# A change to a kernel

A Trainium2 kernel in raw Bass. Each change is traced through the code before it is run; then its result is given, and at the end why.

## The inputs

From the reference program:

~~~python
D_MODEL = 1024
BATCH = 1
SEQ = 128
DEPTH = 1
DEC_BATCH = 1
DEC_SEQ = 256
PAST_LEN = 128
GRID_W = 64
N_HEADS_A = 8
HEAD_DIM_A = 64
D_ATT = N_HEADS_A * HEAD_DIM_A
KH_MAX = 8
KW = 16
Q_BLOCK = 128
D_RNN = 512
N_RG_BLOCKS = 8
RG_BLOCK = D_RNN // N_RG_BLOCKS
CONV_W = 4
CONV_PAD = (2, 1)
RG_C = 8.0
N_EXPERTS = 64
TOP_K = 8
N_GROUPS = 8
TOPK_GROUP = 4
D_EXPERT = 256
D_SHARED = 256
ROUTED_SCALE = 2.5
N_MOD = 6
EPS = 1e-6
NEG = -1e30
D_IN = 3 * D_ATT + 2 * D_RNN + 2 * D_MODEL
SPLITS = (D_ATT, 2 * D_ATT, 3 * D_ATT, 3 * D_ATT + D_RNN, 3 * D_ATT + 2 * D_RNN, 3 * D_ATT + 2 * D_RNN + D_MODEL)
kernel_name = "hybrid_natten_rglru_moe_diffusion_step"
~~~

The reference program's inputs, by name, type and shape:

~~~text
x_prompt: float32 [1, 128, 1024]
x_sample: float32 [1, 256, 1024]
cache_k: float32 [1, 1, 128, 8, 64]
cache_v: float32 [1, 1, 128, 8, 64]
state_h_fwd: float32 [1, 1, 512]
state_h_bwd: float32 [1, 1, 512]
c: float32 [1, 1024]
c_ctx: float32 [1024]
norm1_g: float32 [1, 1024]
norm2_g: float32 [1, 1024]
final_g: float32 [1024]
w_ada: float32 [1, 1024, 6144]
b_ada: float32 [1, 6144]
w_in: float32 [1, 1024, 4608]
rpb: float32 [1, 8, 15, 31]
conv_w: float32 [1, 4, 512]
conv_b: float32 [1, 512]
rg_wa: float32 [1, 2, 8, 64, 64]
rg_ba: float32 [1, 2, 512]
rg_wx: float32 [1, 2, 8, 64, 64]
rg_bx: float32 [1, 2, 512]
rg_lam: float32 [1, 2, 512]
w_pa: float32 [1, 512, 1024]
w_pb: float32 [1, 512, 1024]
w_out: float32 [1, 1024, 1024]
w_router: float32 [1, 1024, 64]
b_router: float32 [1, 64]
w_gate_e: float32 [1, 64, 1024, 256]
w_up_e: float32 [1, 64, 1024, 256]
w_down_e: float32 [1, 64, 256, 1024]
w_gate_s: float32 [1, 1024, 256]
w_up_s: float32 [1, 1024, 256]
w_down_s: float32 [1, 256, 1024]
~~~

## The kernel

This version passes the check below. Parts that the changes do not touch are left out, as marked.

~~~python
from contextlib import ExitStack
import concourse.bass as bass
from concourse import mybir
F32 = mybir.dt.float32
BF16 = mybir.dt.bfloat16
I32 = mybir.dt.int32
F32R = mybir.dt.float32r
ALU = mybir.AluOpType
ACT = mybir.ActivationFunctionType
AX = mybir.AxisListType.X
P = 128
D = 1024
KD = D // P
NCTX, NLAT = 128, 256
NTOK = NCTX + NLAT
TT = NTOK // P
# ... lines 17 to 29 left out
CAP = P
HALF = P // 2
ORDER0, ORDER = "HHHHLLLLLL", "HLLHLHLLHL"
NGRP, EPG, BPG = 4, 16, 10
NPASS_BLK = NGRP * BPG
MAXPASS = 4
RING = 5
UN = BPG
NK = 3
NBLK = NPASS_BLK * MAXPASS
NSIDE = 2 * NPASS_BLK
# ... lines 41 to 47 stand in the diff
TABLES = 3 + 7
RC = 387
LAT0 = 131
NTAB = NBLK + 4
NVEC = 52
LOWEST = -3.0e38
CH = 256
# ... lines 55 to 60 left out
def hybrid_step(nc, x_prompt, x_sample, cache_k, cache_v, state_f, state_b, c, c_ctx,
# ... lines 62 to 66 left out
    with ctx:
# ... lines 68 to 70 left out
        def at(name, shape, kb, dt=F32):
            return nc.alloc_sbuf_tensor_at(name, shape, dt, offset=int(base + kb * KB))
        def sem(name):
            return ctx.enter_context(nc.semaphore(name))
        bank = [ctx.enter_context(nc.psum_tensor(f"bank{i}", [P, 512], F32)) for i in range(8)]
        x_sb = at("x_sb", [P, TT, D], 0)
        gate_ffn = at("gate_ffn", [P, 2, D], 24)
        final_g_sb = at("final_g_sb", [P, D], 32)
# ... lines 79 to 123 left out
        slot_gate = little("slot_gate", [P, UN])
        rank_of = little("rank_of", [P, 4, P])
        EX = 44
# ... lines 127 to 138 left out
        xhat = at("xhat", [P, TT, D], EX + 60)
# ... lines 140 to 153 left out
        gate_mix = at("gate_mix", [P, 2, D], 12)
# ... lines 155 to 166 left out
        m_late = at("m_late", [P, D], 28)
        m_row = [at(f"m_row{i}", [P, D], EX + 155.5 + 4 * i) for i in range(2)]
# ... lines 169 to 172 left out
        xg = [at(f"xg{i}", [P, D], 12 + 4 * i) for i in range(2)]
# ... lines 174 to 180 left out
        xhat2 = at("xhat2", [P, TT, D], EX + 150.5)
        h2_row = at("h2_row", [P, TT, D], EX + 150.5)
        shared_sb = at("shared_sb", [P, D], EX + 56)
        x_t = at("x_t", [P, KD * CAP], EX + 108)
        zeros = at("zeros", [P, D], EX + 108)
        a_sh = at("a_sh", [P, TT, 2 * CAP], EX + 112)
        y_sb = [at(f"y_sb{i}", [P, D], EX + 116 + 4 * i) for i in range(2)]
# ... lines 188 to 240 left out
        limit[0] = EX + 163.5
        seq_expert = little("seq_expert", [1, MAXPASS * NE], I32)
        ffn = [at(f"ffn{t}", [P, D], EX + 4 * t) for t in range(TT)]
        ffn_b = [at(f"ffn_b{t}", [P, D], EX + 12 + 4 * t) for t in range(TT)]
        squared = [at(f"squared{t}", [P, D], EX + 24 + 4 * t) for t in range(TT)]
        place_r = at("place_r", [P, NTOK], EX + 112, F32R)
# ... lines 247 to 254 stand in the diff
        y_dram = nc.dram_tensor("y_dram", (2 * NTOK, D), F32, kind="Internal").ap()
        in_order = (6, 7, 0, 1, 8, 9, 2, 3, 4, 5) + tuple(range(10, 18))
        pair = lambda j: [("ada", 8 + 2 * j), ("ada", 9 + 2 * j)]
        chunks = [("ada", i) for i in range(8)] + [("in", j) for j in in_order[:4]] + pair(0) + [("in", j) for j in in_order[4:6]]
        for j in range(1, 8):
            chunks += [("in", in_order[5 + j])] + pair(j)
# ... lines 261 to 270 left out
        number = {c: n for n, c in enumerate(chunks)}
        project_of = [(j, m) for j in in_order for m in range({4: 1, 5: TT}.get(j, 2))]
        VALUE_BANK = (2, 3, 1)
        through = {j: n + 1 for n, (j, m) in enumerate(project_of)}
# ... lines 275 to 277 left out
        splits = [n for n, (kind, i) in enumerate(chunks) if kind != "ada" and (kind, i) != ("in", in_order[0])]
        split_no = {n: j for j, n in enumerate(splits)}
        arrival, so_far = [], [0] * (SLOTS + 2)
        for n, (kind, i) in enumerate(chunks):
            so_far[slot[n]] += 16
            arrival.append(so_far[slot[n]])
        S = {n: sem(n) for n in """added cond_loaded vec_loaded cache_loaded bias_loaded block_loaded
# ... lines 285 to 294 left out
            gates_made sides_mm sides_evac picks_made sorted_mm gu_used dn_used b_zero
            sh_mm sh_silu sh_act sh_at_mm sh_at shd_mm shd_evac shared_loaded early_mm
            dve_step pool_turn sp_turn num_step onehot_ready idx_mm idx_ready xgt_mm x_first x_second silu_done act_ready
            at_mm a_ready y_ready x2_ready y_done out_stored late_row dn_half y_half y_low place_made place_mm place_out""".split()}
        chunk_loaded = [sem(f"chunk_loaded{i}") for i in range(SLOTS + 2)]
        gathered = [sem(f"gathered{i}") for i in range(2)]
        rows_loaded = [sem(f"rows_loaded{t}") for t in range(TT)]
# ... lines 302 to 306 left out
            def go(ins):
                count[0] += 1
                ins.then_inc(s, 1)
                eng.wait_ge(s, count[0])
# ... lines 311 to 313 left out
        def experts_of(order):
# ... lines 315 to 318 left out
            assert n == EPG
            return blocks
        turns = {True: experts_of(ORDER0), False: experts_of(ORDER)}
# ... lines 322 to 330 left out
        first_half = (("router_loaded", 16), ("shared_loaded", 48), ("bias_loaded", 32))
# ... lines 332 to 334 left out
        SLOT0 = [x % RING for x in range(EPG)]
        heavy_slot, light_slots = 3, (1, 2, 4, 0)
        SLOT, lights = [], 0
        for x in range(EPG):
# ... lines 339 to 345 left out
        def earlier(x, first):
            if first:
                return max((y for y in range(x) if SLOT0[y] == SLOT0[x]), default=None)
            return max(y for y in range(-EPG, x) if SLOT[y % EPG] == SLOT[x])
# ... lines 350 to 354 left out
        for x in range(EPG):
            assert earlier(x, False) >= 0 or earlier(x, False) + EPG >= max(y for y in range(EPG) if SLOT0[y] == SLOT[x])
        assert not {SLOT[x] for x in turns[False][-1]} & {1, 2}
        assert [SLOT0[x] for x in turns[False][-1]] == [SLOT[x] for x in turns[False][-1]]
        assert max(PLACED) < UN - 2
        assert {SLOT[x] for x in turns[False][UN - 3]} == {1, 2}
        assert not {SLOT[x] for u in (UN - 2, UN - 1) for x in turns[False][u]} & {1, 2}
        def placed_in(last):
            return ENDING if last else PLACED
        def is_placed(u, first, last=False):
            return not first and u % UN in placed_in(last and u >= 0)
        def scatters_ahead(b, u, last=False):
            back = 1 if u < 0 else 0
            here = placed_in(last and not back)
# ... lines 369 to 374 stand in the diff
            return slice(0, P) if len(order_x) == 1 else slice(HALF * order_x.index(x), HALF * order_x.index(x) + HALF)
        def split_high(act, n):
            j = split_no[n]
            act.wait_ge(chunk_loaded[slot[n]], arrival[n])
            if j >= HIGHS:
                act.wait_ge(S[used[splits[j - HIGHS]][0]], used[splits[j - HIGHS]][1])
# ... lines 381 to 392 left out
        def half_rows(h):
            return slice(DH * (h % 2), DH * (h % 2) + DH)
# ... lines 395 to 397 left out
        def _(sp):
            def load_weights(n):
                kind, i = chunks[n]
                dst, loaded = chunk_raw[slot[n]], chunk_loaded[slot[n]]
                if before_in_slot[n] is not None:
                    sp.wait_ge(S[used[before_in_slot[n]][0]], used[before_in_slot[n]][1])
                cols = slice(i * CH, (i + 1) * CH)
                by_k = dst[:, :].rearrange("p (k n) -> p k n", k=KD)
                if kind == "ada" and i < 8:
                    a, c = divmod(i, 4)
                    sp.dma_start(dst[:, :].rearrange("p (k n) -> p k n", k=2),
                                 w_ada[0].rearrange("(p k) n -> p k n", k=KD)[:, 2 * c:2 * c + 2, D * MODS[a]:D * MODS[a] + D]).then_inc(loaded, 16)
                elif kind == "ada":
                    a, h, r = i // 4, i // 2 % 2, i % 2
                    at_c = D * MODS[a] + 512 * h
                    sp.dma_start(dst[:, :].rearrange("p (k n) -> p k n", k=NQ),
                                 w_ada[0].rearrange("(p k) n -> p k n", k=KD)[:, NQ * r:NQ * r + NQ, at_c:at_c + 512]).then_inc(loaded, 16)
                elif kind == "in" and i in (4, 5):
                    at_c = 2 * DATT
                    sp.dma_start(dst[:, :].rearrange("p (k n) -> p k n", k=4),
                                 w_in[0].rearrange("(p k) n -> p k n", k=KD)[:, 4 * (i - 4):4 * (i - 4) + 4, at_c:at_c + DATT]).then_inc(loaded, 16)
                elif kind == "in":
                    sp.dma_start(by_k, w_in[0].rearrange("(p k) n -> p k n", k=KD)[:, :, cols]).then_inc(loaded, 16)
                elif kind in ("pa", "pb"):
                    w = w_pa if kind == "pa" else w_pb
                    sp.dma_start(dst[:, :].rearrange("p (k n) -> p k n", k=4),
                                 w[0].rearrange("(k p) n -> p k n", p=P)[:, :, 512 * i:512 * i + 512]).then_inc(loaded, 16)
                else:
                    at_k, at_c = 4 * (i % 2), 512 * (i // 2)
                    sp.dma_start(dst[:, :].rearrange("p (k n) -> p k n", k=4),
                                 w_out[0].rearrange("(k p) n -> p k n", p=P)[:, at_k:at_k + 4, at_c:at_c + 512]).then_inc(loaded, 16)
            for t in range(TT):
                src = x_prompt[0] if t == 0 else x_sample[0, (t - 1) * P:t * P, :]
                sp.dma_start(x_sb[:, t, :], src).then_inc(rows_loaded[t], 16)
            for n in range(len(chunks)):
                load_weights(n)
            def load_gu(x, group, e):
                k, y = slot_of(x, group is None), earlier(x, group is None)
                if group is None:
                    if y is not None:
                        sp.wait_ge(S["gu_used"], y + 1)
                    elif k == RING - 1:
                        sp.wait_ge(S["sh_mm"], TT)
                else:
                    sp.wait_ge(S["gu_used"], group * EPG + (y + 1))
                    sp.sem_inc(S["sp_turn"], 1)
                for g, w in enumerate((w_gate_e, w_up_e)):
                    sp.dma_start(gu[k][:, 2048 * g:2048 * g + 2048],
                                 w[0, e].rearrange("a (p k) n -> (a p) (k n)", k=KD)).then_inc(gu_ready[k], 16)
            def load_dn(x, group, e):
                k, y = slot_of(x, group is None), earlier(x, group is None)
                if group is None:
                    if y is not None:
                        sp.wait_ge(S["dn_used"], y + 1)
                else:
                    sp.wait_ge(S["dn_used"], group * EPG + (y + 1))
                    sp.sem_inc(S["sp_turn"], 1)
                sp.dma_start(dn[k][:, :], w_down_e[0, e].rearrange("a (p k) n -> (a p) (k n)", k=2)).then_inc(dn_ready[k], 16)
            def expert_at(n):
                return bass.ds(sp.value_load(seq_expert[0:1, n], min_val=0, max_val=NE - 1), 1)
            sp.wait_ge(S["o_evac"], NSTEP)
            for g, w in enumerate((w_gate_s, w_up_s)):
                sp.dma_start(shared_gu[:, 2048 * g:2048 * g + 2048], w[0].rearrange("(p k) n -> p (k n)", k=KD)).then_inc(S["shared_loaded"], 16)
            sp.wait_ge(S["out_mm"], 12)
            for n, x in enumerate(FIRST_FOUR):
                if n == FIXED - 1:
                    sp.wait_ge(S["sides_mm"], 1)
                    sp.wait_ge(S["h2_stored"], 16 * TT)
                load_gu(x, None, slice(n, n + 1))
                load_dn(x, None, slice(n, n + 1))
            sp.wait_ge(S["passes_ready"], 1)
            passes = sp.value_load(more_i[0:1, 0:1], min_val=0, max_val=MAXPASS - 1) + 1
            late = []
            for u in range(BPG):
                now = [(x, expert_at(slice(x, x + 1))) for x in turns[True][u] if x not in FIRST_FOUR]
                for n, (x, e) in enumerate(now):
                    load_gu(x, None, e)
                    if x == FIXED:
                        sp.dma_start(shared_dn[:, :], w_down_s[0].rearrange("(p k) n -> p (k n)", k=2)).then_inc(S["shared_loaded"], 16)
# ... lines 477 to 479 left out
            sp.wait_ge(S["passes_ready"], 2)
            with sp.Fori(1, passes * NGRP) as b:
                late = [(x, expert_at(bass.ds(b * EPG + (x - EPG), 1))) for x in turns[False][-1]]
                for u in range(BPG):
                    now = [(x, expert_at(bass.ds(b * EPG + x, 1))) for x in turns[False][u]]
                    for x, e in now:
                        load_gu(x, b, e)
# ... lines 487 to 499 stand in the diff
            sp.wait_ge(S["out_stored"], 16 * TT)
        @block.gpsimd
        def _(pool):
            go = link(pool, S["pool_step"])
            go(pool.memset(ident[:, :], 0.0))
            pool.affine_select(out=ident[:, :], in_=ident[:, :], compare_op=ALU.not_equal, fill=1.0, base=0,
# ... lines 506 to 517 left out
            for r in range(2):
                rows = slice(GW * r, GW * r + GW)
# ... lines 520 to 530 left out
            def rms(n):
                for t in range(TT):
                    pool.wait_ge(S["squares_summed"], TT * n + t + 1)
                    at_t = rstd[:, n, t:t + 1]
                    go(pool.tensor_scalar(at_t, sumsq[:, n, t:t + 1], 1.0 / D, EPS, ALU.mult, ALU.add))
# ... lines 536 to 554 left out
            for d in range(2):
                for kind, w in enumerate((rg_wa, rg_wx)):
                    for par in range(2):
                        rows = slice(DH * par, DH * par + DH)
# ... lines 559 to 567 left out
            for kind, sides in enumerate((1, 2)):
# ... lines 569 to 580 left out
            for a in range(4, 6):
# ... lines 582 to 584 left out
                pool.dma_start(m_row[a % 2][2:3, :], b_ada[0:1, D * MODS[a]:D * MODS[a] + D]).then_inc(S["row_biased"], 16)
# ... lines 586 to 593 left out
            pool.dma_start(y_dram.rearrange("(t p) d -> p t d", p=P), zeros[:, :].unsqueeze(1).to_broadcast([P, 2 * TT, D])
# ... lines 595 to 608 left out
            go(pool.tensor_scalar(fixed_col[:, :], fixed_col[:, :], 0.0, 131072.0, ALU.max, ALU.mult))
# ... lines 610 to 614 left out
            late = NE - EPG
            side = lambda ap: ap[:, 2 * BPG:NSIDE].rearrange("p (g u h) -> p g u h", u=BPG // 2, h=2)
            seq = lambda ap: ap[:, EPG:NE].rearrange("p (g x) -> p g x", x=EPG // 2)
            count(side_rank[:, 0:2 * FIXED], [[1, FIXED], [0, 2]], 0)
            count(side_rank[:, 2 * FIXED:2 * BPG], [[1, EPG - FIXED]], HEAVY)
            count(side(side_rank)[:, :, 0, :], [[2, late // 8], [0, 2]], FIXED)
            count(side(side_rank)[:, :, 3, :], [[2, late // 8], [0, 2]], FIXED + 1)
            count(side(side_rank)[:, :, 1:3, :], [[6, late // 8], [1, 4]], HEAVY + EPG - FIXED)
            count(side(side_rank)[:, :, 4, :], [[6, late // 8], [1, 2]], HEAVY + EPG - FIXED + 4).then_inc(S["tables_made"], 1)
            count(seq_rank[:, 0:FIXED], [[1, FIXED]], 0)
            count(seq_rank[:, FIXED:EPG], [[1, EPG - FIXED]], HEAVY)
            count(seq(seq_rank)[:, :, 0], [[2, late // 8]], FIXED)
            count(seq(seq_rank)[:, :, 5], [[2, late // 8]], FIXED + 1)
            count(seq(seq_rank)[:, :, 1:5], [[6, late // 8], [1, 4]], HEAVY + EPG - FIXED)
            count(seq(seq_rank)[:, :, 6:8], [[6, late // 8], [1, 2]], HEAVY + EPG - FIXED + 4).then_inc(S["tables_made"], 1)
            count(expert_no[:, :], [[0, 1]], 0, 1).then_inc(S["tables_made"], 1)
            every = lambda ap: ap.rearrange("p (g u h) -> p g u h", u=BPG // 2, h=2)
# ... lines 632 to 652 left out
            def gather(i, u):
                pool.wait_ge(S["idx_ready"], 2 * i + 2)
                pool.sem_inc(S["pool_turn"], 1)
# ... lines 656 to 658 left out
            def scatter(i, u, ahead, first=False):
                pool.wait_ge(S["y_ready"], i + 1)
                if not first:
                    pool.sem_inc(S["pool_turn"], 1)
                if not (isinstance(i, int) and i == 0):
                    pool.wait_ge(S["added"], ahead)
                pool.sem_inc(S["pool_turn"], 1)
                pool.indirect_dma_start(y_dram[:, :],
                                        bass.IndirectOffsetOnAxis(ap=slot_row[:, u % UN:u % UN + 1], axis=0),
                                        y_sb[u % 2][:, :], None, bounds_check=2 * NTOK - 1,
                                        oob_is_err=False, compute_op=ALU.add).then_inc(S["added"], 16)
            def block_turn(b, first, last=False):
                for u in range(UN):
# ... lines 672 to 675 left out
                    if first and u == UN - 1:
                        pool.wait_ge(S["x2_ready"], TT)
                        for t in range(TT):
                            pool.memset(ffn_acc[t][:, :], 0.0).then_inc(S["zero_filled"], 1)
# ... lines 680 to 685 left out
            passes = pool.value_load(more_i[0:1, 0:1], min_val=0, max_val=MAXPASS - 1) + 1
# ... lines 687 to 692 left out
        def _(act):
# ... lines 694 to 698 left out
            def squares(n, junk, signal):
                for t in range(TT):
                    if n == 0:
                        act.wait_ge(rows_loaded[t], 16)
# ... lines 703 to 732 left out
            def evacuate(n):
# ... lines 734 to 736 left out
                if j == 4:
                    act.sem_inc(S["w_evac"], 1)
# ... lines 739 to 875 left out
            act.dma_start(final_g_sb[:, :], final_g.rearrange("(a n) -> a n", a=1).to_broadcast([P, D])).then_inc(S["late_loaded"], 16)
# ... lines 877 to 925 left out
            passes = act.value_load(more_i[0:1, 0:1], min_val=0, max_val=MAXPASS - 1) + 1
# ... lines 927 to 930 left out
            def rows_out(i, u, done, free, place=False):
                act.wait_ge(S["dn_half"], i + 1)
                act.wait_ge(S["idx_ready"], 2 * i + 2)
                if not (isinstance(i, int) and i <= 1):
                    act.wait_ge(S["added"], free)
                for half in range(2):
                    if half:
                        act.wait_ge(S["dn_used"], done)
# ... lines 939 to 945 left out
            def block_turn(b, first, last=False):
                for u in range(UN):
                    i = u if first else b * UN + u
                    experts = turns[first][u]
                    act.wait_ge(S["gu_used"], experts[-1] + 1 if first else b * EPG + (experts[-1] + 1))
# ... lines 951 to 970 left out
            act.wait_ge(S["dn_half"], passes * NPASS_BLK)
            act.activation(y_hi[1][:, 0:512], bank[3][:, :], ACT.Copy, scale=slot_gate[:, UN - 1:UN]).then_inc(S["y_half"], 1)
            act.wait_ge(S["dn_used"], passes * NE)
            act.activation(y_hi[1][:, 512:1024], bank[7][:, :], ACT.Copy, scale=slot_gate[:, UN - 1:UN]).then_inc(S["y_ready"], 1)
# ... lines 975 to 980 left out
        def _(pe):
# ... lines 982 to 1256 left out
            def shared_down(t, outs):
                pe.wait_ge(S["sh_at"], t + 1)
                for half in range(2):
                    for k in range(2):
                        mm = pe.matmul(outs[half][:, :], a_sh[:, t, k * CAP:(k + 1) * CAP],
                                       shared_dn[:, k * D + 512 * half:k * D + 512 * half + 512], start=(k == 0), stop=(k == 1))
                    mm.then_inc(S["shd_mm"], 1)
            def early_rows(n, cols):
                for t in range(TT):
                    mm = pe.matmul(bank[7][:, cols], onehot[n][:, t, :], row_tab[:, n, t, cols], start=(t == 0), stop=(t == TT - 1))
# ... lines 1267 to 1291 left out
            for n in range(2):
# ... lines 1293 to 1295 left out
                early_rows(n, slice(0, 2)).then_inc(S["idx_mm"], 1)
# ... lines 1297 to 1311 left out
            for n in range(2):
                if n:
                    pe.wait_ge(S["num_step"], 4)
                early_rows(n, slice(2, 8)).then_inc(S["early_mm"], 1)
# ... lines 1316 to 1322 left out
            passes = pe.value_load(more_i[0:1, 0:1], min_val=0, max_val=MAXPASS - 1) + 1
# ... lines 1324 to 1328 left out
            def gate_up(u, b, first):
                experts = turns[first][u]
                for x in experts:
                    pe.wait_ge(gu_ready[slot_of(x, first)], turn_of(x, None if first else b) * 32)
                for k in range(KD):
                    for x in experts:
                        at_x = rows_of(x, experts)
                        cols = slice(k * CAP + at_x.start, k * CAP + at_x.stop)
                        wide = gu[slot_of(x, first)][:, :].rearrange("p (g k n) -> p g k n", g=2, n=FE)
                        mm = pe.matmul(bank[2 + u % 2][at_x, :].rearrange("p (g n) -> p g n", g=2), x_t[:, cols], wide[:, :, k, :],
# ... lines 1339 to 1341 left out
            def down(u, b, first, outs=(bank[5], bank[6])):
                experts = turns[first][u]
# ... lines 1344 to 1349 left out
                for half in range(2):
                    for k in range(2):
                        for x in experts:
                            at_x = rows_of(x, experts)
                            cols = slice(k * CAP + at_x.start, k * CAP + at_x.stop)
                            wc = slice(k * D + 512 * half, k * D + 512 * half + 512)
                            mm = pe.matmul(outs[half][at_x, :], a_t[:, cols], dn[slot_of(x, first)][:, wc], start=(k == 0), stop=(k == 1))
                            if half == 1 and k == 1:
                                mm.then_inc(S["dn_used"], 1)
                            elif k == 1 and x == experts[-1]:
# ... lines 1360 to 1365 stand in the diff
                pe.wait_ge(S["x_first"], i + 3)
                pe.wait_ge(S["x_second"], i + 3)
                pe.wait_ge(S["place_made"], ahead(1) + 1)
                def product(n, y, start):
                    t, half, out = outs[n]
                    return pe.matmul(out[:, :], place_r[:, t * P:(t + 1) * P], y[:, halves[half]], start=start, stop=not start)
                pe.wait_ge(S["y_half"], ahead(1) + 1)
                for n in range(3):
                    product(n, y_r[at_y], True)
                pe.wait_ge(S["y_ready"], i + 1)
                pe.wait_ge(S["a_ready"], i + 2)
# ... lines 1377 to 1388 stand in the diff
                ahead = lambda each: places_ahead(b, UN - 2, each, True)
                def product(n, which, y, start=False, stop=False):
                    t, half, out = outs[n]
                    return pe.matmul(out[:, :], place_end[which][:, t * P:(t + 1) * P], y[which][:, halves[half]], start=start, stop=stop)
                pe.wait_ge(S["place_made"], ahead(1) + 2)
                pe.wait_ge(S["y_half"], ahead(1) + 1)
                for n in range(3):
                    product(n, 0, y_hi, start=True)
                pe.wait_ge(S["y_ready"], b * UN + (UN - 1))
                pe.wait_ge(S["a_ready"], b * UN + UN)
                product(3, 0, y_hi, start=True)
                pe.wait_ge(S["y_low"], ahead(2) + 1)
                for n in range(3):
                    product(n, 0, y_lo)
                pe.wait_ge(S["y_low"], ahead(2) + 2)
                product(3, 0, y_lo)
                for n in range(4, 6):
                    product(n, 0, y_hi, start=True)
                    product(n, 0, y_lo)
# ... lines 1408 to 1410 left out
                for n in range(3):
                    product(n, 1, y_hi)
                pe.wait_ge(S["y_ready"], b * UN + UN)
                for n in range(3, 6):
                    product(n, 1, y_hi)
                pe.wait_ge(S["y_low"], ahead(2) + 3)
                for n in range(3):
                    product(n, 1, y_lo, stop=True).then_inc(S["place_mm"], 1)
                pe.wait_ge(S["y_low"], ahead(2) + 4)
                for n in range(3, 6):
                    product(n, 1, y_lo, stop=True).then_inc(S["place_mm"], 1)
            def block_turn(b, first, last=False):
                for u in range(UN):
# ... lines 1424 to 1426 left out
                    after_place = u >= 2 and is_placed(u - 2, first, last)
                    if after_place:
                        pe.wait_ge(S["place_out"], places_ahead(b, u - 2, 6, last) + 1)
# ... lines 1430 to 1438 left out
                    if after_place:
                        pe.wait_ge(S["place_out"], places_ahead(b, u - 2, 6, last) + 6)
# ... lines 1441 to 1446 left out
                    elif not first:
# ... lines 1448 to 1465 left out
                    if u and is_placed(u - 1, first, last) and not (last and u == UN - 1):
# ... lines 1467 to 1476 left out
            with pe.Fori(1, passes * NGRP - 1) as b:
                block_turn(b, False)
            block_turn(passes * NGRP - 1, False, True)
        @block.vector
        def _(dve):
            go = link(dve, S["dve_step"])
            CW, CB, BA, BX, LAM, H0 = 0, 16, 20, 28, 36, 44
            def normalise(n, t, dst, signal):
                dve.tensor_scalar(dst[:, t, :], x_sb[:, t, :], rstd[:, n, t:t + 1], None, ALU.mult).then_inc(signal, 1)
# ... lines 1486 to 1499 left out
            def scales(dst, i, g):
                go(dve.scalar_tensor_tensor(dst[:, :, :], mod_t[:, i, :, :], 1.0,
                                            g[:, :].unsqueeze(2).to_broadcast([P, KD, 2]), ALU.add, ALU.mult))
# ... lines 1503 to 1511 left out
            for k in range(KD):
                ins = dve.tensor_scalar(h_t[:, k, P:NTOK], bank[2 + k // 2][:, (k % 2) * 2 * P:(k % 2 + 1) * 2 * P],
                                        scale1[:, k, 1:2], mod_t[:, 0, k, 1:2], ALU.mult, ALU.add)
                if k % 4 == 3:
                    ins.then_inc(S["h_made"], 1)
            for half in range(2):
                ks = slice(4 * half, 4 * half + 4)
# ... lines 1519 to 1523 left out
            go(dve.tensor_scalar(neg_lam[:, :], vec_t[:, LAM:LAM + 8], -1.0, None, ALU.mult))
# ... lines 1525 to 1541 left out
            dve.tensor_scalar(decay[:, :], softplus[:, :], -RG_C / 2, None, ALU.mult).then_inc(S["decay_ready"], 1)
# ... lines 1543 to 1590 left out
            for s in range(NSTEP + 1):
# ... lines 1592 to 1598 left out
                if s < NSTEP:
# ... lines 1600 to 1618 left out
                    for e in range(2):
                        dve.wait_ge(S["exp_done"], 2 * s + e + 1)
                        go(dve.reciprocal(row_inv[:, e:e + 1], row_sum[:, e:e + 1]))
                        dve.tensor_scalar(e_sb[:, e, 0:n], e_sb[:, e, 0:n], row_inv[:, e:e + 1], None, ALU.mult).then_inc(S["p_ready"], 1)
# ... lines 1623 to 1639 left out
            for i in range(2):
                for m in range(4):
                    dve.wait_ge(S["merge_mm"], 8 * i + m + 1)
                    g = ga[:, 4 * i + m, :]
                    dve.scalar_tensor_tensor(g, g, 1.0, bank[m][:, 0:NTOK], ALU.add, ALU.mult).then_inc(S["merge_gated"], 1)
                split_low(dve, number[("out", 0)] if i else number[("pa", 1)])
                for m in range(4):
                    dve.wait_ge(S["merge_mm"], 8 * i + m + 5)
                    g = gb[:, 4 * i + m, :]
                    dve.scalar_tensor_tensor(g, g, 1.0, bank[4 + m][:, 0:NTOK], ALU.add, ALU.mult).then_inc(S["merge_gated"], 1)
# ... lines 1650 to 1670 left out
            for n in range(2 * TT):
                half, t = divmod(n, TT)
                cols = slice(512 * half, 512 * half + 512)
                dve.wait_ge(S["out_mm"], TT * (2 * half + 1) + t + 1)
                go(dve.tensor_tensor(gated[:, n % 2, :], bank[t if half == 0 else (3, 0, 1)[t]][:, :], gate_mix[:, int(t > 0), cols], ALU.mult))
                dve.tensor_tensor(x_sb[:, t, cols], x_sb[:, t, cols], gated[:, n % 2, :], ALU.add).then_inc(S["out_done"], 1)
# ... lines 1677 to 1704 left out
            go(dve.tensor_scalar(group_pen[:, :, :], group_mask[:, :, :], BIG, -BIG, ALU.mult, ALU.add))
            by_group = lambda ap: ap.rearrange("p t (g e) -> p (t g) e", e=GE)
            spread = lambda ap: ap.rearrange("p t g -> p (t g)").unsqueeze(2).to_broadcast([P, TT * NG, GE])
            go(dve.tensor_tensor(by_group(masked[:, :, :]), by_group(biased[:, :, :]), spread(group_mask[:, :, :]), ALU.mult))
# ... lines 1709 to 1717 left out
            go(dve.tensor_tensor(gates[:, :, :], score[:, :, :], chosen[:, :, :], ALU.mult))
            go(dve.tensor_reduce(gate_sum[:, :], gates[:, :, :], AX, ALU.add))
            go(dve.reciprocal(gate_sum[:, :], gate_sum[:, :]))
            for t in range(TT):
                ins = dve.tensor_scalar(gates[:, t, :], gates[:, t, :], gate_sum[:, t:t + 1], SCALED, ALU.mult, ALU.mult)
# ... lines 1723 to 1726 left out
            go(dve.scalar_tensor_tensor(key_col[:, :], bank[0][0:NE, NE:NE + 1], float(NE), key_col_bias[:, :], ALU.mult, ALU.add))
            go(dve.scalar_tensor_tensor(keys[:, :], bank[0][0:NE, 0:NE], float(NE), key_bias[:, :], ALU.mult, ALU.add))
# ... lines 1729 to 1745 left out
            def slot_gates(u):
                for side, rows in enumerate((slice(0, HALF), slice(HALF, P))):
                    dve.tensor_reduce(slot_gate[rows, u:u + 1], bank[7][rows, 2 + 3 * side:5 + 3 * side], AX,
# ... lines 1749 to 1759 left out
            def shared_act(t):
# ... lines 1761 to 1763 left out
                dve.tensor_tensor(act_sb[:, :], silu_sb[:, :], bank[SHARED_BANK[t]][:, FE:2 * FE], ALU.mult).then_inc(S["sh_act"], 1)
# ... lines 1765 to 1786 left out
            go(dve.tensor_tensor(fill[:, :], bank[0][:, 256:256 + NSIDE], inv_cap[:, :], ALU.mult))
# ... lines 1788 to 1807 left out
            kinds = lambda order, kind: [u for u, c in enumerate(order) if c == kind]
            def later_experts():
                more = seq_expert[:, NE:MAXPASS * NE].rearrange("a (r x) -> a r x", x=NE)
                again = lambda ap, n: ap.unsqueeze(1).to_broadcast([1, MAXPASS - 1, n])
                go(dve.tensor_copy(more[:, :, EPG:NE], again(seq_expert[:, EPG:NE], NE - EPG)))
                for kind in "HL":
                    for u, v in zip(kinds(ORDER0, kind), kinds(ORDER, kind)):
                        x, y, n = turns[True][u][0], turns[False][v][0], len(turns[True][u])
                        go(dve.tensor_copy(more[:, :, y:y + n], again(seq_expert[:, x:x + n], n)))
                dve.engine_nop().then_inc(S["passes_ready"], 1)
            def later_tables(tab):
                go(dve.tensor_copy(tab(1)[:, BPG:NPASS_BLK], tab(0)[:, BPG:NPASS_BLK]))
# ... lines 1820 to 1826 left out
            def later_passes(u):
                if u == 2:
                    later_experts()
                elif u == 3:
                    later_tables(table)
                elif u == 4:
                    later_tables(rows)
                elif 5 <= u < 5 + MAXPASS - 1:
                    later_ranks(u - 4)
            passes = dve.value_load(more_i[0:1, 0:1], min_val=0, max_val=MAXPASS - 1) + 1
            def shared_add(t):
                dve.wait_ge(S["bc_evac"], 8)
                dve.wait_ge(S["shd_evac"], 2 * t + 2)
                go(dve.tensor_tensor(shared_sb[:, :], shared_sb[:, :], gate_ffn[:, int(t > 0), :], ALU.mult))
                dve.tensor_tensor(x_sb[:, t, :], x_sb[:, t, :], shared_sb[:, :], ALU.add).then_inc(S["x2_ready"], 1)
# ... lines 1842 to 1857 stand in the diff
                        place_low(u - 1, b, 0, last)
                    dve.wait_ge(S["at_mm"], i + 1)
                    dve.tensor_copy(a_t[:, :], bank[4][:, 0:FE]).then_inc(S["a_ready"], 1)
                    if placing:
                        place_low(u - 1, b, 1, last)
                    if ending:
                        ending_low(b, 0, 1)
                    if not last or u + 3 < UN:
                        numbers(i + 3, u + 3)
                    if not last or u + 4 < UN:
                        select(i + 4, u + 4, first)
                    if first:
# ... lines 1870 to 1883 stand in the diff
                    ending_sums(b)
            def acc_add(b, t):
                if t == 0:
# ... lines 1887 to 1898 stand in the diff
                dve.tensor_scalar(place_end[n][:, :], tok_no[:, :], slot_val[:, u:u + 1], float(EMPTY),
                                  ALU.subtract, ALU.is_equal).then_inc(S["place_made"], 1)
            def ending_low(b, n, half):
                u, cols = UN - 2 + n, slice(512 * half, 512 * half + 512)
                if half:
                    dve.wait_ge(S["y_ready"], b * UN + (u + 1))
                else:
                    dve.wait_ge(S["y_half"], places_ahead(b, UN - 2, 1, True) + (n + 1))
                dve.scalar_tensor_tensor(y_lo[n][:, cols], bank[((5, 6), (3, 7))[n][half]][:, :], slot_gate[:, u:u + 1],
                                         y_hi[n][:, cols].bitcast(F32), ALU.mult, ALU.subtract).then_inc(S["y_low"], 1)
            def ending_sums(b):
                outs = place_outs(UN - 1)
                for t in range(TT):
# ... lines 1912 to 1923 stand in the diff
                dve.tensor_scalar(place_r[:, :], tok_no[:, :], slot_val[:, v:v + 1], float(EMPTY),
                                  ALU.subtract, ALU.is_equal).then_inc(S["place_made"], 1)
            def place_low(v, b, half, last=False):
                at_y, cols = v % 2, slice(512 * half, 512 * half + 512)
# ... lines 1928 to 1937 stand in the diff
                    cols = slice(512 * half, 512 * half + 512)
                    dve.wait_ge(S["place_mm"], places_ahead(b, v, 6, last) + n + 1)
                    dve.tensor_tensor(ffn_acc[t][:, cols], ffn_acc[t][:, cols], out[:, :], ALU.add).then_inc(S["place_out"], 1)
            numbers(2, 2)
            shared_a(2)
            block_turn(0, True)
            dve.wait_ge(S["zero_filled"], 7 + TT + 1)
            with dve.Fori(1, passes * NGRP - 1) as b:
                block_turn(b, False)
            block_turn(passes * NGRP - 1, False, True)
            for t in range(TT):
                dve.wait_ge(S["rstd_made"], 2 * TT + t + 1)
                dve.scalar_tensor_tensor(x_sb[:, t, :], x_sb[:, t, :], rstd[:, 2, t:t + 1], final_g_sb[:, :],
                                         ALU.mult, ALU.mult).then_inc(S["y_done"], 1)
# ... lines 1952 to 1955 left out
def kernel(**inputs):
# ... lines 1957 to 1966 left out
    for i, shape in enumerate(_OUTS):
# ... lines 1968 to 1971 left out
~~~

## The check

Each version is built for the chip and then run in the instruction-level simulator with its race detector on. The run must end, and the outputs must be finite and agree with the reference within bounds. A version can fail by a data race, a semaphore race, a deadlock, NaN or inf, wrong values, a read of memory that it has not written, or a refusal by the build. The simulator fills memory that was never written with NaN and refuses most reads of bytes that still belong to an earlier tile.

## Change 1, to the kernel above

~~~diff
--- before.py
+++ after.py
@@ -41,7 +41,7 @@
 FIXED = 4
 PLACED = (0, 2, 4, 5, 7)
 SCATTERED = BPG - len(PLACED)
-ENDING = (0, 2, BPG - 2, BPG - 1)
+ENDING = (0, 2, BPG - 3, BPG - 2, BPG - 1)
 HEAVY = 16
 EMPTY = 1024
 MARK = 4096.0
@@ -247,8 +247,9 @@
         tok_no = at("tok_no", [P, NTOK], EX + 113.5)
         y_r = [at(f"y_r{i}", [P, D], EX + 116 + 4 * i, F32R) for i in range(2)]
         y_hi = [y_r[0], at("y_hi", [P, D], EX + 36, F32R)]
+        y_lo_end = at("y_lo_end", [P, D], 12, F32R)
         y_lo = [at(f"y_lo{i}", [P, D], EX + 44 - 4 * i, F32R) for i in range(2)]
-        place_end = [place_r, at("place_end", [P, NTOK], EX + 108, F32R)]
+        place_end = [place_r, at("place_end", [P, NTOK], 16, F32R)]
         ffn_acc = [at(f"ffn_acc{t}", [P, D], EX + 48 + 4 * t) for t in range(TT)]
         rpb_dram = nc.dram_tensor("rpb_dram", (7 * H, GW * P), F32, kind="Internal").ap()
         h2_dram = nc.dram_tensor("h2_dram", (NTOK, D), F32, kind="Internal").ap()
@@ -369,6 +370,8 @@
             return b * (16 * SCATTERED) + 16 * (len(PLACED) - SCATTERED * back + sum(v not in here for v in range(u % UN)))
         def places_ahead(b, v, each, last=False):
             return b * (each * len(PLACED)) + each * (placed_in(last).index(v) - len(PLACED))
+        def low_rows(v, last):
+            return y_lo_end if last and v == UN - 3 else y_r[1 - v % 2]
         def place_outs(u):
             return [(0, 0, bank[2 + (u + 1) % 2]), (1, 0, bank[0]), (2, 0, bank[1]), (0, 1, bank[4]), (1, 1, bank[5]), (2, 1, bank[6])]
         def rows_of(x, order_x):
@@ -487,13 +490,15 @@
                     for x, e in late:
                         load_dn(x, b - 1 if u == 0 else b, e)
                     late = now
+            sp.wait_ge(S["added"], scatters_ahead(passes * NGRP - 1, UN - 1, True))
+            sp.sem_inc(S["sp_turn"], 1)
+            sp.wait_ge(S["dn_used"], (passes * NGRP - 1) * EPG + (turns[False][UN - 3][-1] + 1))
+            sp.sem_inc(S["sp_turn"], 1)
+            for t in range(TT):
+                sp.dma_start(ffn[t][:, :], y_dram[t * P:(t + 1) * P, :]).then_inc(S[first_half[t][0]], 16)
+                sp.dma_start(ffn_b[t][:, :], y_dram[NTOK + t * P:NTOK + (t + 1) * P, :]).then_inc(rows_loaded[t], 16)
             for x in turns[False][-1]:
                 load_dn(x, passes * NGRP - 1, expert_at(bass.ds(passes * NE + (x - EPG), 1)))
-            sp.wait_ge(S["added"], scatters_ahead(passes * NGRP - 1, UN - 1, True))
-            sp.sem_inc(S["sp_turn"], 1)
-            for t in range(TT):
-                sp.dma_start(ffn[t][:, :], y_dram[t * P:(t + 1) * P, :]).then_inc(S[first_half[t][0]], 16)
-                sp.dma_start(ffn_b[t][:, :], y_dram[NTOK + t * P:NTOK + (t + 1) * P, :]).then_inc(rows_loaded[t], 16)
             for t in range(TT):
                 sp.wait_ge(S["y_done"], t + 1)
                 sp.dma_start(out_rows(t), x_sb[:, t, :]).then_inc(S["out_stored"], 16)
@@ -1360,6 +1365,7 @@
                                 mm.then_inc(S["dn_half"], 1)
             def place(v, b, last=False):
                 i, at_y = b * UN + v, v % 2
+                y_low = low_rows(v, last)
                 ahead = lambda each: places_ahead(b, v, each, last)
                 outs = place_outs(v + 1)
                 halves = [slice(0, 512), slice(512, 1024)]
@@ -1377,12 +1383,12 @@
                 product(3, y_r[at_y], True)
                 pe.wait_ge(S["y_low"], ahead(2) + 1)
                 for n in range(3):
-                    product(n, y_r[1 - at_y], False).then_inc(S["place_mm"], 1)
+                    product(n, y_low, False).then_inc(S["place_mm"], 1)
                 pe.wait_ge(S["y_low"], ahead(2) + 2)
-                product(3, y_r[1 - at_y], False).then_inc(S["place_mm"], 1)
+                product(3, y_low, False).then_inc(S["place_mm"], 1)
                 for n in range(4, 6):
                     product(n, y_r[at_y], True)
-                    product(n, y_r[1 - at_y], False).then_inc(S["place_mm"], 1)
+                    product(n, y_low, False).then_inc(S["place_mm"], 1)
             def place_ending(b):
                 outs = place_outs(UN - 1)
                 halves = [slice(0, 512), slice(512, 1024)]
@@ -1842,16 +1848,20 @@
             def block_turn(b, first, last=False):
                 for u in range(UN):
                     i = u if first else b * UN + u
+                    if last and u == UN - 1:
+                        for n in range(2):
+                            ending_matrix(n)
+                        sums_both(0)
                     dve.wait_ge(S["silu_done"], i + 1)
                     dve.tensor_tensor(act_sb[:, :], silu_sb[:, :], bank[2 + u % 2][:, FE:2 * FE],
                                       ALU.mult).then_inc(S["act_ready"], 1)
                     if not last or u + 1 < UN:
                         x_copy(i + 1)
                     ending = last and u == UN - 1
+                    if ending:
+                        sums_gate(0)
                     placing = u and is_placed(u - 1, first, last) and not ending
                     if ending:
-                        for n in range(2):
-                            ending_matrix(n)
                         ending_low(b, 0, 0)
                     if placing:
                         place_matrix(u - 1)
@@ -1870,14 +1880,17 @@
                         later_passes(u)
                     for t in shared_turn(u, first):
                         shared_add(t)
-                    if placing:
+                    if placing and last and u == UN - 2:
+                        place_gated(u - 1, b)
+                    elif placing:
                         place_sums(u - 1, b, last)
                     if last and 5 <= u < 5 + TT:
                         acc_add(b, u - 5)
                 if last:
-                    sums_both(0)
-                    sums_gated(0)
+                    sums_in(0)
                     sums_both(1)
+                    sums_gate(1)
+                    sums_in(1)
                     for half in range(2):
                         ending_low(b, 1, half)
                     sums_both(2)
@@ -1887,12 +1900,22 @@
                     dve.wait_ge(S["place_out"], places_ahead(b, ENDING[1], 6, True) + 6)
                 go(dve.tensor_tensor(ffn_acc[t][:, :], ffn_acc[t][:, :], gate_ffn[:, int(t > 0), :], ALU.mult))
                 go(dve.tensor_tensor(x_sb[:, t, :], x_sb[:, t, :], ffn_acc[t][:, :], ALU.add))
+            def place_gated(v, b):
+                for n, (t, half, out) in enumerate(place_outs(v + 1)):
+                    cols = slice(512 * half, 512 * half + 512)
+                    dve.wait_ge(S["place_mm"], places_ahead(b, v, 6, True) + n + 1)
+                    dve.tensor_tensor(ffn_acc[t][:, cols], out[:, :], gate_ffn[:, int(t > 0), cols], ALU.mult).then_inc(S["place_out"], 1)
+                dve.wait_ge(S["place_out"], places_ahead(b, v, 6, True) + 6)
+                for t in range(TT):
+                    ins = dve.tensor_tensor(x_sb[:, t, :], x_sb[:, t, :], ffn_acc[t][:, :], ALU.add)
+                go(ins)
             def sums_both(t):
                 dve.wait_ge(S[first_half[t][0]], first_half[t][1] + 16)
                 dve.wait_ge(rows_loaded[t], 32)
                 go(dve.tensor_tensor(ffn[t][:, :], ffn[t][:, :], ffn_b[t][:, :], ALU.add))
-            def sums_gated(t):
+            def sums_gate(t):
                 go(dve.tensor_tensor(ffn[t][:, :], ffn[t][:, :], gate_ffn[:, int(t > 0), :], ALU.mult))
+            def sums_in(t):
                 go(dve.tensor_tensor(x_sb[:, t, :], x_sb[:, t, :], ffn[t][:, :], ALU.add))
             def ending_matrix(n):
                 u = UN - 2 + n
@@ -1912,12 +1935,12 @@
                     gate = gate_ffn[:, int(t > 0), :]
                     for half, cols in enumerate((slice(0, 512), slice(512, 1024))):
                         dve.wait_ge(S["place_mm"], places_ahead(b, UN - 2, 6, True) + (3 * half + t + 1))
-                        if t == 0:
+                        if t < TT - 1:
                             ins = dve.tensor_tensor(ffn[t][:, cols], outs[t + 3 * half][2][:, :], gate[:, cols], ALU.mult)
                         else:
                             ins = dve.tensor_tensor(ffn[t][:, cols], ffn[t][:, cols], outs[t + 3 * half][2][:, :], ALU.add)
                     go(ins)
-                    if t:
+                    if t == TT - 1:
                         go(dve.tensor_tensor(ffn[t][:, :], ffn[t][:, :], gate, ALU.mult))
                     dve.tensor_tensor(x_sb[:, t, :], x_sb[:, t, :], ffn[t][:, :], ALU.add).then_inc(S["x2_ready"], 1)
             def place_matrix(v):
@@ -1928,10 +1951,10 @@
                 if half:
                     dve.wait_ge(S["y_ready"], b * UN + (v + 1))
                 else:
-                    if not is_placed(v - 1, False, last):
+                    if not is_placed(v - 1, False, last) and not (last and v == UN - 3):
                         dve.wait_ge(S["added"], scatters_ahead(b, v - 1, last) + 16)
                     dve.wait_ge(S["y_half"], places_ahead(b, v, 1, last) + 1)
-                dve.scalar_tensor_tensor(y_r[1 - at_y][:, cols], bank[5 + half][:, :], slot_gate[:, v:v + 1],
+                dve.scalar_tensor_tensor(low_rows(v, last)[:, cols], bank[5 + half][:, :], slot_gate[:, v:v + 1],
                                          y_r[at_y][:, cols].bitcast(F32), ALU.mult, ALU.subtract).then_inc(S["y_low"], 1)
             def place_sums(v, b, last=False):
                 for n, (t, half, out) in enumerate(place_outs(v + 1)):
~~~

### Trace

1. The hunks in order.
   - `ENDING` becomes (0, 2, 7, 8, 9), so unit 7 of the last block is placed, not scattered.
   - `y_lo_end` is new at 12..16 KiB. `place_end[1]` moves from EX+108 to 16..17.5 KiB.
   - `low_rows` picks `y_lo_end` for unit 7 of the last block.
   - SP: the `y_dram` loads into `ffn`/`ffn_b` come before the last `load_dn`, with an added `dn_used` wait.
   - PE `place` reads its low part through `low_rows`.
   - DVE turn 9: both ending matrices and `sums_both(0)` move to the front, and `sums_gate(0)` follows the activation; in turn 8 unit 7 uses `place_gated`.
   - The tail splits gate and add. `ending_sums` uses the short form for t=0 and t=1.
   - `place_low` drops the `added` wait for unit 7 of the last block and writes through `low_rows`.

2. Counts. `places_ahead(b, v, each, True)` gives b*5*each + each*(index-5), with indexes 7→2, 8→3, 9→4. At b=4 unit 7 starts `place_mm` at 120-18=102 and ends at 108, and the ending starts at 120-12=108. The sequence has no gap. `y_low` runs 14,15,16 and then to 20. `place_made` and `y_half` go up by one per placed unit. With four entries the old final index was 3, and with five it is 4, so all `UN - 2` waits shift together.

3. Scatters. The last block now scatters 1, 3, 4, 5, 6. `scatters_ahead(4, 9, True)` is 320+16*(0+5)+80, where `back` is 0: 320 + 16*(5+5-5+...). Correction: `len(PLACED) - SCATTERED * back` with back=0 is 5, plus five unplaced, so 320+160=480. Actual increments: the first block has 10 scatters, three middle blocks have 5 each and the last has 5, so 30*16=480. This agrees, and SP's wait covers every scatter exactly.

4. Are the bytes at 12..20 KiB free? `xg[0]` is 12..16 and `xg[1]` is 16..20. `y_lo_end` is written by DVE in turn 8, in `place_low(7, ...)`. The last gather into `xg[0]` is unit 8's, and its rows were transposed before `x_copy(8)` in turn 7. DVE has also passed `silu_done` for unit 8 by then. No unit 10 exists in the last block. `gate_mix`, also at 12, was read during the output projection only. The write is ordered.

5. `place_end[1]` lies in `xg[1]`, whose last user is unit 9's transposes. It is written at the head of turn 9, before the `silu_done` wait. Turn 8 ended in `place_gated`, which waits for `place_mm`. PE issued those products only after `pe.wait_ge(S["x_first"], i + 3)` and `x_second`; with v=7 these are unit 9's copies. So its transposes are complete. The old home was `x_t`, which would have needed unit 9's gate/up finished. The move removes that conflict.

6. `ending_matrix(0)` rewrites `place_r` early. Its readers are place(7)'s products. `place_gated` waits for all six `place_mm`, and each increment sits on the closing product of its bank, so no reader remains. PE's `place_made` waits read +1 for unit 7 before this and +2 for the ending. The increment is not premature for either.

7. Low and high rows. Unit 7's high rows are in `y_r[1]`. Its low rows once would have gone to `y_r[0]`, which scatter 6 reads and ACT then fills with unit 8's high rows. With `y_lo_end` neither matters, so dropping the `added` wait in `place_low` is sound. PE reads `low_rows(v, last)` after `y_low` +1 and +2, under the same name DVE writes. Does ACT still wait for scatter 6 before filling `y_r[0]`? The `free` value passed to `rows_out` is in left-out lines. Its `added` wait is printed, and scatter 6 precedes unit 7 in the count.

8. Are `ffn` and `ffn_b` (EX..EX+24) free when SP loads them? The asserts say unit 7 uses slots {1, 2} and units 8 and 9 do not. Scatter 7's completion used to imply that unit 7's down products were done. Scatter 7 is gone, and the new wait `dn_used >= (passes*NGRP-1)*EPG + (turns[False][UN-3][-1]+1)` replaces it. PE completes matmuls in order, by the Trainium skill's TensorE page, so gate/up reads of those slots are done too. `y_dram` is complete by step 3.

9. Can the reordering deadlock? SP now waits for down(7) and scatter 6 before loading unit 9's down weights. Neither needs those weights. Unit 8's down weights are issued inside the loop at u=9. DVE then blocks in `sums_both(0)` before unit 9's activation. The DMAs it awaits need scatters through 6 and down(7). Down(7) precedes place(7), whose results DVE already consumed in turn 8. Scatter 6 needs ACT's rows of unit 6 and no DVE work from turn 9. No cycle appears. The order of Pool's turns is left out, but of DVE's work gather 9 needs `numbers` from turn 6 and nothing from turn 9.

10. PSUM. `place_outs(8)` is banks 3, 0, 1, 4, 5, 6. Gate/up 9 writes bank 3. PE's turn 9 has `after_place` true for u-2=7, so it waits for `place_out` +1 and later +6. `place_gated` increments `place_out` once per bank on the reading instruction, six in all. Down(8) into 5 and 6 and the ending's banks 2, 0, 1, 4, 5, 6 follow. One PSUM input and one SBUF input per instruction is legal.

11. Values in `place_gated`. It overwrites `ffn_acc`. `acc_add` at turns 5, 6, 7 already folded places 0 and 2 into `x_sb`, each step through `go`. The product with the gate is then added into `x_sb` after `place_out` +6, so the overwritten rows are visible. Only the third add is awaited; the three touch different rows t, and the queue is strict FIFO. The next reader of `x_sb[:,0]` comes after that `go`, and `sums_both` and `sums_gate` stand between as well.

12. Values in the tail. t=0 and t=1: (ffn+ffn_b)*gate is added by `sums_in`, and then bank*gate is written to `ffn[t]` and added. t=2: `sums_both(2)` leaves the ungated sum; `ending_sums` adds the banks, gates once and adds. Each contribution enters once and is gated once. `x2_ready` still rises once per t. `ffn[t]` is overwritten after `go` of its last read.

13. Weighing. No fault was met. The riskiest new access is `place_end[1]` over `xg[1]`, closed by `x_second >= i + 3` ahead of place(7) and the `place_mm` waits of `place_gated`. The second is the early DMA into slot 1, closed by the new `dn_used` wait. What stays open is ACT's and Pool's left-out turn lines, which appear to follow `is_placed`. The forecast is that the version passes.

Verdict before the run: it passes the check (chance of passing: 84 in 100).

### Result

The version passed the check. It also gave the right result on a Trainium2 chip.

## Why change 1 passed

A near version failed with a data race:

~~~text
RaceCondition: Single-core race (core 0)
WRITE(place_end_232) without proper synchronization with prior op READ(x_t_162) which is PE instruction #3040, but this WRITE is only synchronized with PE instructions through #3039.
Prior Instruction I-7018 :  PE Matmult wait:S[gu_ready0]>=R[PE_tmp_7015] out=[dt.float32@bank3_set:[[512, 64], [1, 512]]] in=[dt.float32@gu4_153_set:[[4096, 128], [2048, 2], [1, 256]], dt.float32@x_t_162_set:[[1024, 128], [1, 64]]] start_tensor_calc=True stop_tensor_calc=False tile_size=(128, 64) tile_position=(0, 0) 
[cut]
~~~

From that version to this one:

~~~diff
--- before.py
+++ after.py
@@ -250,5 +250,5 @@
         y_lo_end = at("y_lo_end", [P, D], 12, F32R)
         y_lo = [at(f"y_lo{i}", [P, D], EX + 44 - 4 * i, F32R) for i in range(2)]
-        place_end = [place_r, at("place_end", [P, NTOK], EX + 108, F32R)]
+        place_end = [place_r, at("place_end", [P, NTOK], 16, F32R)]
         ffn_acc = [at(f"ffn_acc{t}", [P, D], EX + 48 + 4 * t) for t in range(TT)]
         rpb_dram = nc.dram_tensor("rpb_dram", (7 * H, GW * P), F32, kind="Internal").ap()
~~~

The easiest place to break is DVE's last turn. `ending_matrix(n)` now runs before `dve.wait_ge(S["silu_done"], i + 1)`, so PE may still be doing unit 9's gate/up products, which read `x_t`.

The line that keeps it right is `place_end = [place_r, at("place_end", [P, NTOK], 16, F32R)]`. The near version kept `EX + 108`, where `x_t` also starts. Its message names exactly that pair: the write of `place_end` against a PE matmul that reads `x_t` into bank3, unit 9's gate/up bank, with the write ordered only through the PE instruction before it. The rule comes from the message: a write must be ordered after the last read of the same bytes.

At 16 KiB the matrix takes 1.5 KiB of `xg[1]`. Its last user in the last block should be unit 9, by the alternation of the two buffers; the lines that gather into `xg` and transpose from it are left out. PE's `pe.wait_ge(S["x_second"], i + 3)` in `place` for v = 7 asks for unit 9's copies, and `place_gated` makes DVE wait on `place_mm` from those products, in turn 8. So unit 9's rows have been transposed before the early write. `place_r`, the other matrix, is rewritten after all six of those `place_mm` counts.

The trace in hindsight. The forecast was right. Step 5 decided it: it named the old home over `x_t` and the need for unit 9's gate/up to finish, which is the near version's message.

Step 2 is false in "at b=4" and "`y_low` runs 14,15,16 and then to 20". The last b is passes*4-1: 3, 7, 11 or 15. At b = 3, `place_mm` for unit 7 goes 72 to 78, and `y_low` goes 24 to 26, then to 30.

Step 3 is false in "three middle blocks": with one pass there are two, so 25*16 = 400, and `scatters_ahead` gives 240+160 = 400. The agreement stands.

Steps 4, 5, 7, 9 and 13 rested on left-out ACT, PE or Pool lines (for 4 and 5, those that gather into `xg` and transpose from it); the simulator pass settles those only for the simulated run, and the chip run gave the right result.

To carry over. When a write to a scratch buffer is moved ahead of a wait, list the readers of every tensor sharing its bytes and find which earlier wait still covers the last one; if none does, check that its new address has a last reader already waited for.
